# A change to a kernel

A Trainium2 kernel in Tile. Each change is traced through the code before it is run; then its result is given, and at the end why.

## The inputs

From the reference program:

~~~python
D_MODEL = 1024
BATCH = 1
SEQ = 256
DEPTH = 1
N_MIXERS = 2
EPS = 1e-6
ATT_Q_HEADS = 16
ATT_KV_HEADS = 4
ATT_GROUP = ATT_Q_HEADS // ATT_KV_HEADS
ATT_HEAD_DIM = 64
WINDOW = 128
ATT_BLOCK = 128
REL_BUCKETS = 32
REL_MAX_DIST = 128
RET_HEADS = 4
RET_QK_DIM = D_MODEL // RET_HEADS
RET_V_DIM = 2 * RET_QK_DIM
RET_CHUNK = 128
ROPE_BASE = 10000.0
FFN_HIDDEN = -(-8 * D_MODEL // (3 * 256)) * 256
DEPTH_2 = 2
GRID_W = 64
CTX_LEN = 256
LN_EPS = 1e-5
HEAD_DIM = 64
N_HEADS_A = D_MODEL // (2 * HEAD_DIM)
V_DIM = 2 * HEAD_DIM
QK_W = N_HEADS_A * 2 * HEAD_DIM
V_W = N_HEADS_A * V_DIM
ATTN_OUT = V_W
ATTN_SCALE = HEAD_DIM ** -0.5
Q_BLOCK = 128
ROPE_AXIS_PAIRS = HEAD_DIM // 4
CHUNK = 128
SGU_GROUPS = 4
SGU_W = D_MODEL // 2
SGU_GC = SGU_W // SGU_GROUPS
AB_IN = 2 * QK_W + V_W + 2 * SGU_W
AB_OUT = ATTN_OUT + SGU_W
AB_SPLITS = [QK_W, 2 * QK_W, 2 * QK_W + V_W, 2 * QK_W + V_W + SGU_W]
POOL_WINDOWS = (2, 4, 8, 16)
N_POOL_GROUPS = len(POOL_WINDOWS)
P_HEADS = 8
def setup_inputs(seed=0):
    out = dict(first_inputs(seed))
    for name, value in second_inputs(seed + 1).items():
        if name != "x":
            out[name + "_2"] = value
    return out
def setup_inputs(seed=0):
    import zlib
    import numpy as np
    out = dict(_drawn_inputs(seed))
    spreads = {}
    factors = {'att_sink': 64.0,
     'mix_norm_pre': 3.535,
     'mix_norm_post': 2.702,
     'ffn_norm_post': 3.246,
     'ada_b_2': 2.995,
     'diff_lam_2': 5.476,
     'diff_norm_g_2': 23.652,
     'sgu_ln_g_2': 22.225,
     'sgu_ln_b_2': 45.488,
     'sgu_b_2': 7.431,
     'pool_scale_2': 4.878}
    for name, (base, spread) in spreads.items():
        noise = np.random.default_rng([zlib.crc32(name.encode()), seed]).standard_normal(out[name].shape)
        drawn = base * np.exp(spread * noise) if base else spread * noise
        out[name] = __import__('jax').numpy.asarray(drawn.astype(out[name].dtype))
    for name, factor in factors.items():
        out[name] = (out[name] * factor).astype(out[name].dtype)
    return out
~~~

## The kernel

This version passes the check below. Parts that the changes do not touch are left out, as marked.

~~~python
import math
from contextlib import ExitStack
import numpy as np
import concourse.bass as bass
import concourse.tile as tile
from concourse import mybir
from concourse._compat import with_exitstack
F32 = mybir.dt.float32
F32R = mybir.dt.float32r
F16 = mybir.dt.float16
I32 = mybir.dt.int32
U32 = mybir.dt.uint32
AF = mybir.ActivationFunctionType
OP = mybir.AluOpType
AX = mybir.AxisListType.X
P = 128
D = 1024
KD = 8
NTOK = 256
FFT = 22
EPS = 1e-6
LN_EPS = 1e-5
ALPHA = 4.0 ** 0.25
LAM_INIT = 0.8 - 0.6 * math.exp(-0.3 * 0)
NEG = -3.0e38
GSC = 16384.0
PAIRS = [(a, 16 // (a + 1)) for a in range(16)]
NCAND = sum(n for _, n in PAIRS)
C_MPRE, C_MPOST, C_FPRE, C_FPOST = 0, 8, 16, 24
C_AB1, C_AB2 = 32, 80
C_LNG, C_LNB = 176, 208
C_DNG, C_SGUB, C_PSC = 240, 241, 245
NCOLS = 253
K_ID, K_REV, K_COS, K_SIN, K_CAND = 0, 128, 256, 384, 512
NK = 512 + 64
LOOK = 2
class _Weights:
    def __init__(self, plan, load, split):
        self.plan, self.load, self.split = plan, load, split
        self.raw, self.parts = {}, {}
        self.loaded = self.done = self.used = 0
    def load_to(self, n):
        while self.loaded < min(n, len(self.plan)):
            self.raw[self.loaded] = self.load(self.plan[self.loaded][1])
            self.loaded += 1
    def split_to(self, n):
        while self.done < min(n, len(self.plan)):
            self.load_to(self.done + 1)
            r = self.raw.pop(self.done)
            self.parts[self.done] = (r, None) if self.plan[self.done][2] == "raw" else self.split(
                r, self.plan[self.done][2])
            self.done += 1
            self.load_to(self.done + LOOK)
    def ahead(self, n):
        self.split_to(self.used + n)
    def use(self, key, look=LOOK):
        assert self.plan[self.used][0] == key, (self.plan[self.used][0], key)
        self.split_to(self.used + 1 + look)
        w = self.parts.pop(self.used)
        self.used += 1
        return w
def _plan(t):
# ... lines 63 to 66 left out
    p += [(("fo", k), t["ffn_out"][k], None) for k in range(FFT)]
    for g in AB_ORDER:
        p += [(("ab", g, k), t["ab_in"][g, k], None) for k in range(4)]
    p += [(("abo", k), t["ab_out"][k], None) for k in AB_OUT_ORDER]
# ... lines 71 to 76 left out
        def u(a, b):
            return [(("u", li, e), t["u"][li, e], None) for e in range(a, b)]
        def v(a, b, raw=()):
            return [(("v", li, e), t["v"][li, e], "raw" if e in raw else None) for e in range(a, b)]
        p += u(0, 112) + v(0, 16) + u(112, 128) + v(16, 64, V_RAW) + v(64, 128)
    return p
AB_ORDER = (2, 0, 6, 7, 3, 4, 1, 5)
AB_OUT_ORDER = (8, 9, 10, 11, 0, 1, 2, 3, 4, 5, 6, 7)
V_RAW = tuple(range(18, 60, 4))
@with_exitstack
def tile_two_blocks(ctx: ExitStack, tc: tile.TileContext, t: dict, taps=None):
# ... lines 88 to 90 left out
    const = ctx.enter_context(tc.tile_pool(name="const", bufs=1))
    p_t4 = ctx.enter_context(tc.tile_pool(name="t4", bufs=4))
    p_raw = ctx.enter_context(tc.tile_pool(name="raw", bufs=5))
    p_hi = ctx.enter_context(tc.tile_pool(name="hi", bufs=3))
    p_lo = ctx.enter_context(tc.tile_pool(name="lo", bufs=3))
    p_h = ctx.enter_context(tc.tile_pool(name="hT", bufs=1))
    p_big = ctx.enter_context(tc.tile_pool(name="big", bufs=7))
    p_s1 = ctx.enter_context(tc.tile_pool(name="s1", bufs=5))
    p_sm = ctx.enter_context(tc.tile_pool(name="sm", bufs=16))
    p_c8 = ctx.enter_context(tc.tile_pool(name="c8", bufs=6))
    p_pk = ctx.enter_context(tc.tile_pool(name="pk", bufs=1))
    ps_mm = ctx.enter_context(tc.tile_pool(name="mm", bufs=8, space=bass.MemoryType.PSUM))
    p_dr = ctx.enter_context(tc.tile_pool(name="dr", bufs=1, space=bass.MemoryType.DRAM))
    ctx.enter_context(tc.manual_schedule())
    adma = nc.scalar.dma_start
    vec, act, pool, pe, dma = nc.vector, nc.scalar, nc.gpsimd, nc.tensor, nc.sync.dma_start
    def tap(name, src, view=None):
        if name in taps:
            dma(out=taps[name] if view is None else view(taps[name]), in_=src)
    def tap_acc(name, acc):
        if name in taps:
            for i in range(4):
                y = s1(512)
                vec.tensor_copy(out=y, in_=acc[i])
                tap(name, y, lambda a, i=i: a[i // 2 * P:i // 2 * P + P, i % 2 * 512:i % 2 * 512 + 512])
    def mm(shape):
        n = int(np.prod(shape[1:]))
        v = ps_mm.tile([P, 512], F32, tag="mm", name="mm")[:, 0:n]
        return v.rearrange("p (a b) -> p a b", b=shape[2]) if len(shape) == 3 else v
    def t4(n=1024, dt=F32):
        b = p_t4.tile([P, 1024], F32, tag="t4", name="t4")
        return (b if dt == F32 else b.bitcast(dt))[:, 0:n]
    def s1(n=256, dt=F32):
        return p_s1.tile([P, 512], dt, tag="s1", name="s1")[:, 0:n]
    def sm(n):
        return p_sm.tile([P, 16], F32, tag="sm", name="sm")[:, 0:n]
    def c8():
        return p_c8.tile([P, 8], F32, tag="c8", name="c8")
    def big(dt=F32):
        return p_big.tile([P, 4096], dt, tag="big", name="big")
    def big_T(dt, n=16):
        b = big(dt).rearrange("p (k n) -> p k n", n=NTOK)
        return [b[:, i * n:(i + 1) * n, :] for i in range(16 // n)]
    def hT_tiles():
        return (p_h.tile([P, KD, NTOK], F32R, tag="hTh", name="hTh"),
                p_h.tile([P, KD, NTOK], F32R, tag="hTl", name="hTl"))
    def chunks_of(x):
        return [x[:, i // 2, (i % 2) * 512:(i % 2) * 512 + 512] for i in range(4)]
    def load(src):
        r = p_raw.tile([P, 1024], F32, tag="raw", name="raw")
        dma(out=r, in_=src)
        return r
    def hilo(src, hi, lo, eng=None):
        act.activation(out=hi, in_=src, func=AF.Copy)
        (eng or vec).tensor_tensor(out=lo, in0=src, in1=hi.bitcast(F32), op=OP.subtract)
    def split(r, eng):
        hi = p_hi.tile([P, 1024], F32R, tag="hi", name="hi")
        lo = p_lo.tile([P, 1024], F32R, tag="lo", name="lo")
        hilo(r, hi, lo, pool if eng == "pool" else vec)
        return hi, lo
    W = _Weights(_plan(t), load, split)
    def mm3(out, parts):
        n = len(parts)
        for i, (sh, sl, mh, ml) in enumerate(parts):
            pe.matmul(out, lhsT=sh, rhs=mh, start=(i == 0), stop=False)
            pe.matmul(out, lhsT=sh, rhs=ml, start=False, stop=False)
            pe.matmul(out, lhsT=sl, rhs=mh, start=False, stop=(i == n - 1))
    def gemm_t(out, w, hT):
        wh, wl = [x.rearrange("p (k c) -> p k c", c=P) for x in w]
        mm3(out, [(wh[:, k, :], wl[:, k, :], hT[0][:, k, :], hT[1][:, k, :]) for k in range(KD)])
# ... lines 161 to 163 left out
        for hf in halves:
# ... lines 165 to 174 left out
    TAIL = 2
    def gemm_rows(acc, sTs, keys, first=True, pumps=0):
        n = len(sTs)
        for k in range(n - TAIL):
            gemm_n(acc, sTs[k], W.use(keys[k]), first and k == 0, False)
            pump(pumps)
        return [(sTs[k], W.use(keys[k], n - k)) for k in range(n - TAIL, n)]
    def gemm_tail(acc, tail, hf):
        for i, (sT, w) in enumerate(tail):
            gemm_n(acc, sT, w, False, i == len(tail) - 1, (hf,))
    fill_q = []
    credit = [0.0]
    def fill(budget):
        credit[0] = min(credit[0] + budget, 3.0) if fill_q else 0.0
        while fill_q and credit[0] > 0:
            c, f = fill_q.pop(0)
            f()
            credit[0] -= c
    def fill_all():
        while fill_q:
            fill_q.pop(0)[1]()
    pending = []
    def pump(n):
        while n > 0 and pending:
            try:
                next(pending[0])
                n -= 1
            except StopIteration:
                pending.pop(0)
    def drain():
        pump(10 ** 6)
    mods = [const.tile([P, 48], F32, name=f"mod{i}") for i in range(4)]
    def ada(w, row, mod, bcol, chunks, group=8, loaded=None):
        chunks = list(chunks)
        nxt = None if loaded else load(w[chunks[0]])
        for i, j in enumerate(chunks):
            if loaded:
                r = loaded[i]
            else:
                r = nxt
                if i + 1 < len(chunks):
                    nxt = load(w[chunks[i + 1]])
            vec.scalar_tensor_tensor(out=r, in0=r, scalar=1.0, in1=row, op0=OP.mult, op1=OP.mult,
                                     accum_out=mod[:, j:j + 1])
            if j % group == group - 1:
                s = slice(j - group + 1, j + 1)
                vec.tensor_tensor(out=mod[:, s], in0=mod[:, s], in1=cols[:, bcol + s.start:bcol + s.stop], op=OP.add)
            yield
    def silu_row(row):
        act.activation(out=row, in_=row, func=AF.Silu)
        return row
    def row_of(col8):
        out = t4()
        for q in range(2):
            b = mm([P, 4, P])
            for i in range(4):
                pe.matmul(b[:, i, :], lhsT=col8[:, q * 4 + i:q * 4 + i + 1].to_broadcast([P, P]), rhs=ident,
                          start=True, stop=True)
            act.activation(out=out[:, q * 512:q * 512 + 512], in_=b.rearrange("p a b -> p (a b)"), func=AF.Copy)
        return out
    def row_dma(src):
        r = t4()
        dma(out=r, in_=src.partition_broadcast(P))
        return r
    def cmul(a, b):
        o = c8()
        vec.tensor_tensor(out=o, in0=a, in1=b, op=OP.mult)
        return o
    def fold(sc, sh, g=None, b=None):
        s = c8()
        if g is None:
            vec.tensor_scalar(out=s, in0=sc, scalar1=1.0, scalar2=None, op0=OP.add)
            return s, sh
        vec.scalar_tensor_tensor(out=s, in0=sc, scalar=1.0, in1=g, op0=OP.add, op1=OP.mult)
        if b is None:
            return s, sh
        o = c8()
        vec.scalar_tensor_tensor(out=o, in0=sc, scalar=1.0, in1=b, op0=OP.add, op1=OP.mult)
        vec.tensor_tensor(out=o, in0=o, in1=sh, op=OP.add)
        return s, o
    def T_banks(qs=range(4)):
        return {q: mm([P, 2, NTOK]) for q in qs}
    def T_half(bs, src, hf):
        for q, b in bs.items():
            for i in range(2):
                dc = q * 2 + i
                pe.transpose(b[:, i, hf * P:hf * P + P], src[:, hf, dc * P:dc * P + P], ident)
    def T_out(bs, sc, sh, dst, tapname=None, on_vec=(1, 3)):
        for q, b in bs.items():
            f = s1(512).rearrange("p (a b) -> p a b", b=NTOK)
            for i in range(2):
                dc = q * 2 + i
                a, o = sc[:, dc:dc + 1], sh[:, dc:dc + 1]
                if q in on_vec:
                    vec.tensor_scalar(out=f[:, i, :], in0=b[:, i, :], scalar1=a, scalar2=o, op0=OP.mult, op1=OP.add)
                else:
                    act.activation(out=f[:, i, :], in_=b[:, i, :], func=AF.Identity, scale=a, bias=o)
            if tapname:
                tap(tapname, f, lambda a, q=q: a[:, q * 2:q * 2 + 2, :])
            hilo(f, dst[0][:, q * 2:q * 2 + 2, :], dst[1][:, q * 2:q * 2 + 2, :])
    def rsqrt(out, var, eps, mul=1.0):
        n = out.shape[-1]
        v = sm(n)
        vec.tensor_scalar(out=v, in0=var, scalar1=mul, scalar2=eps, op0=OP.mult, op1=OP.add)
        pool.tensor_tensor(out=out, in0=v, in1=mhalf[:, 0:n], op=OP.pow)
    def rms_scale(chunks):
        ss = sm(2)
        for i in range(2):
            act.activation(out=s1(512), in_=chunks[i], func=AF.Square, scale=D ** -0.5, accum_out=ss[:, i:i + 1])
        v = sm(1)
        vec.scalar_tensor_tensor(out=v, in0=ss[:, 0:1], scalar=EPS, in1=ss[:, 1:2], op0=OP.add, op1=OP.add)
        r = sm(1)
        pool.tensor_tensor(out=r, in0=v, in1=mhalf[:, 0:1], op=OP.pow)
        return r
    def rms_mul(src, dst, hf, r):
        c, d = [chunks_of(z)[hf * 2:hf * 2 + 2] for z in (src, dst)]
        act.activation(out=d[0], in_=c[0], func=AF.Copy, scale=r)
        vec.tensor_scalar(out=d[1], in0=c[1], scalar1=r, scalar2=None, op0=OP.mult)
    def rms_half(src, dst, hf):
        rms_mul(src, dst, hf, rms_scale(chunks_of(src)[hf * 2:hf * 2 + 2]))
    def rms_rows(acc, row, hf):
        r = rms_scale(acc[hf * 2:hf * 2 + 2])
        y = [s1(512) for _ in range(2)]
        for i in range(2):
            vec.tensor_tensor(out=y[i], in0=acc[hf * 2 + i], in1=row[:, i * 512:i * 512 + 512], op=OP.mult)
        return y, r
    def rms_residual(yr, X, hf):
        y, r = yr
        for i, x in enumerate(chunks_of(X)[hf * 2:hf * 2 + 2]):
            vec.scalar_tensor_tensor(out=x, in0=y[i], scalar=r, in1=x, op0=OP.mult, op1=OP.add)
    def ln_stats(src):
        n = src.shape[-1]
        k = n // 512
        st_ = p_c8.tile([P, 2, 6], F32, tag="st", name="st")
        for i in range(k):
            vec.bn_stats(out=st_[:, i, :], in_=src[:, i * 512:i * 512 + 512])
        mv = sm(2)
        vec.bn_aggr(out=mv, in_=st_[:, 0:k, :])
        r = sm(1)
        rsqrt(r, mv[:, 1:2], LN_EPS)
        return mv[:, 0:1], r
    def ln_residual(acc, grow, X, n_out, hf):
        xc, nn = chunks_of(X), chunks_of(n_out)
        i = hf * 2
        for c in range(2):
            tmp = s1(512)
            vec.tensor_tensor(out=tmp, in0=acc[i + c], in1=grow[:, c * 512:c * 512 + 512], op=OP.mult)
            vec.scalar_tensor_tensor(out=xc[i + c], in0=xc[i + c], scalar=ALPHA, in1=tmp, op0=OP.mult, op1=OP.add)
        mu, r = ln_stats(X[:, hf, :])
        nb = sm(1)
        vec.scalar_tensor_tensor(out=nb, in0=mu, scalar=-1.0, in1=r, op0=OP.mult, op1=OP.mult)
        act.activation(out=nn[i + 1], in_=xc[i + 1], func=AF.Identity, scale=r, bias=nb)
        vec.tensor_scalar(out=nn[i], in0=xc[i], scalar1=r, scalar2=nb, op0=OP.mult, op1=OP.add)
    def affine(X, n, lgrow, lbrow, engines):
        for i, (xc, nn) in enumerate(zip(chunks_of(X), chunks_of(n))):
            s = slice((i % 2) * 512, (i % 2) * 512 + 512)
            e = engines[i]
            e.tensor_tensor(out=xc, in0=nn, in1=lgrow[:, s], op=OP.mult)
            e.tensor_tensor(out=xc, in0=xc, in1=lbrow[:, s], op=OP.add)
    cols = const.tile([P, NCOLS], F32, name="cols")
    kst = const.tile([P, NK], F32, name="kst")
    xn = big().rearrange("p (z s d) -> p z s d", z=2, s=2)
    X, N = xn[:, 0], xn[:, 1]
    xspill = p_dr.tile([NTOK, D], F32, name="xspill")
    crow = t4()
    dma(out=crow, in_=t["c"].partition_broadcast(P))
    mhalf = const.tile([P, 2], F32, name="mhalf")
# ... lines 342 to 349 left out
    def kv_load(k):
        dma(out=kvw[:, k * 1024:k * 1024 + 1024], in_=t["att_kv"][k])
# ... lines 352 to 360 left out
    first = ada(t["ada1"], crow, mod1, C_AB1, order, 2, early)
    next(first)
    ident = kst[:, K_ID:K_ID + P]
    rev = kst[:, K_REV:K_REV + P]
# ... lines 365 to 367 left out
    rb = const.tile([32, 16], F32, name="rb")
    sink = const.tile([P, 16], F32, name="sink")
    oh = t4(512)
    msk = t4(512)
    btab = p_dr.tile([16, 512], F32, name="btab")
# ... lines 373 to 375 left out
    adma(out=sink, in_=t["sink"].partition_broadcast(P))
    next(first)
    b = mm([P, 512])
    pe.matmul(b[0:16, :], lhsT=rb, rhs=oh[0:32, :], start=True, stop=True)
    bs = T_banks()
    for hf in range(2):
        rms_half(X, N, hf)
        T_half(bs, N, hf)
        next(first)
    vec.tensor_tensor(out=msk[0:16, :], in0=b[0:16, :], in1=msk[0:16, :], op=OP.add)
    dma(out=btab, in_=msk[0:16, :])
    hT = hT_tiles()
# ... lines 388 to 393 left out
    s1c = const.tile([P, 8], F32, name="s1c")
    for k2 in range(4):
        j = k2 * 2
        for _ in range(4):
            next(first, None)
        vec.scalar_tensor_tensor(out=s1c[:, j:j + 2], in0=mod1[:, 8 + j:10 + j], scalar=1.0,
                                 in1=cols[:, C_MPRE + j:C_MPRE + j + 2], op0=OP.add, op1=OP.mult)
        T_out({k2: bs[k2]}, s1c, mod1[:, 0:8], hT, "h1", ())
        wh, wl = split(kvw[:, k2 * 1024:k2 * 1024 + 1024], None)
        for kk in range(2):
            k = j + kk
# ... lines 405 to 418 left out
    def q_tile(j):
        b = mm([P, NTOK])
        gemm_t(b, W.use(("q", j), 1), hT)
        act.activation(out=qT[:, j, :], in_=b, func=AF.Copy, scale=0.125)
    for hf in range(2):
# ... lines 424 to 427 left out
        for hf in range(2):
# ... lines 429 to 431 left out
    for hf in range(2):
        pe.matmul(b[:, 1 - hf, :], lhsT=rev, rhs=kv[:, hf, 256:512], start=True, stop=True)
    act.activation(out=vR, in_=b, func=AF.Copy)
    pending.append(ada(t["ada1"], crow, mod1, C_AB1, range(16, 40)))
    oTh, oTl = big_T(F32R, 8)
    pT_all = big()
    pT_buf = [pT_all[:, 512 * i:512 * i + 512].rearrange("p (s q) -> p s q", q=NTOK) for i in range(8)]
    st = {}
    def a_scores(u):
# ... lines 441 to 446 left out
        for hf in range(2):
            pe.matmul(b[:, hf, :], lhsT=qT[pr, j, hf * P:hf * P + P], rhs=kT[pr, kt, :], start=True, stop=True)
        lg = s1(512).rearrange("p (s q) -> p s q", q=NTOK)
        for hf in range(2):
            vec.tensor_tensor(out=lg[:, hf, :], in0=b[:, hf, :],
                              in1=biases[head // 8][:, head % 8, P * hf:P * hf + NTOK], op=OP.add)
        m = sm(2)
        vec.tensor_reduce(out=m, in_=lg, axis=AX, op=OP.max)
        nm = sm(2)
        vec.tensor_scalar(out=nm, in0=m, scalar1=sk, scalar2=-1.0, op0=OP.max, op1=OP.mult)
        st["l", u] = lg, nm, sk
    def a_exp(u):
        lg, nm, sk = st.pop(("l", u))
        dn = sm(4)
        for hf in range(2):
            act.activation(out=lg[:, hf, :], in_=lg[:, hf, :], func=AF.Exp, bias=nm[:, hf:hf + 1],
                           accum_out=dn[:, hf:hf + 1])
        act.activation(out=dn[:, 2:4], in_=nm, func=AF.Exp, bias=sk)
        st["e", u] = lg, dn
    def a_norm(u):
        lg, dn = st.pop(("e", u))
        rc = sm(2)
        vec.tensor_tensor(out=rc, in0=dn[:, 0:2], in1=dn[:, 2:4], op=OP.add)
        vec.reciprocal(out=rc, in_=rc)
        vec.tensor_scalar(out=lg[:, 0, :], in0=lg[:, 0, :], scalar1=rc[:, 0:1], scalar2=None, op0=OP.mult)
        act.activation(out=lg[:, 1, :], in_=lg[:, 1, :], func=AF.Copy, scale=rc[:, 1:2])
        st["p", u] = lg
    def a_transpose(u):
        lg = st.pop(("p", u))
        b = mm([P, 2, NTOK])
        for s in range(2):
            for hf in range(2):
                pe.transpose(b[:, s, hf * P:hf * P + P], lg[:, hf, s * P:s * P + P], ident)
        pT = pT_buf[u % 8]
        act.activation(out=pT, in_=b, func=AF.Copy)
        st["t", u] = pT
    def a_values(u):
        j, par = divmod(u, 2)
        pT = st.pop(("t", u))
        if par == 0:
            st["o", j] = mm([P, NTOK])
        o = st["o", j]
        kvh = 2 * (j // 4) + par
        for s in range(2):
            pe.matmul(o[64 * par:64 * par + 64, :], lhsT=vR[:, s, kvh * 64:kvh * 64 + 64], rhs=pT[:, s, :],
                      start=(s == 0), stop=(s == 1))
    def a_out(j):
        hilo(st.pop(("o", j)), oTh[:, j, :], oTl[:, j, :])
    acc_o = []
    def o_tile(k):
        if k == 0:
            acc_o.extend(mm([P, 512]) for _ in range(4))
        gemm_n(acc_o, (oTh[:, k, :], oTl[:, k, :]), W.use(("o", k)), k == 0, False)
    for u in range(16 + 5):
        if u == 12:
            prow_c = cmul(mod1[:, 16:24], cols[:, C_MPOST:C_MPOST + 8])
        if 0 <= u - 1 < 16:
            a_norm(u - 1)
        if u < 16:
            a_scores(u)
        if u >= 5 and u % 2 == 1 and (u - 5) // 2 < 8:
            a_out((u - 5) // 2)
        if u % 2:
            W.ahead(2)
        if 0 <= u - 2 < 16:
            a_transpose(u - 2)
        if 0 <= u - 3 < 16:
            a_values(u - 3)
        if u < 16:
            a_exp(u)
        if u % 2 == 0 and u // 2 + 1 < 8:
            q_tile(u // 2 + 1)
        if u >= 16:
            o_tile(u - 16)
        pump(2 if u in (13, 17, 20) else 1)
    acc = acc_o
    prow = row_of(prow_c)
    tail = gemm_rows(acc, [(oTh[:, k, :], oTl[:, k, :]) for k in range(5, 8)], [("o", k) for k in range(5, 8)], False)
    bs = T_banks()
    gemm_tail(acc, tail, 0)
    gemm_tail(acc, tail, 1)
    yr = [rms_rows(acc, prow, 0)]
    rms_residual(yr[0], X, 0)
    drain()
    s2c, b2c = fold(mod1[:, 32:40], mod1[:, 24:32], cols[:, C_FPRE:C_FPRE + 8])
    yr.append(rms_rows(acc, prow, 1))
    r0 = rms_scale(chunks_of(X)[0:2])
    rms_residual(yr[1], X, 1)
    rms_mul(X, N, 0, r0)
    T_half(bs, N, 0)
    r1 = rms_scale(chunks_of(X)[2:4])
    W.ahead(1)
    rms_mul(X, N, 1, r1)
    T_half(bs, N, 1)
    W.ahead(2)
    tap("x1a", X, lambda a: a.rearrange("(s p) d -> p s d", p=P))
    hT = hT_tiles()
    T_out(bs, s2c, b2c, hT)
    cT = big_T(F32R, 8)
    CB = big()
    rp = [CB[:, 512 * i:512 + 512 * i] for i in range(4)]
    crow2 = CB[:, 2048:3072]
    ccrow = CB[:, 3072:4096]
    dma(out=ccrow, in_=t["c_ctx"].partition_broadcast(P))
    dma(out=crow2, in_=t["c_2"].partition_broadcast(P))
    for hf in range(2):
        dma(out=N[:, hf, :], in_=t["ctx"][hf * P:hf * P + P, :])
    mod2, mod3, modc = mods[1], mods[2], mods[3]
    pending.append(ada(t["ada2"][0], ccrow, modc, C_AB2, range(0, 16)))
    pending.append(ada(t["ada1"], crow, mod1, C_AB1, range(40, 48)))
    pending.append(ada(t["ada2"][0], crow2, mod2, C_AB2, range(0, 48)))
    uh, ul = big_T(F32R)[0], big_T(F32R)[0]
    uh2, ul2 = big_T(F32R, 8)
    uT = [(uh[:, j, :], ul[:, j, :]) if j < 16 else (uh2[:, j - 16, :], ul2[:, j - 16, :]) for j in range(FFT)]
    def ff_post(j, b):
        a = s1()
        act.activation(out=a, in_=b[:, 0, :], func=AF.Silu)
        u = s1()
        vec.tensor_tensor(out=u, in0=a, in1=b[:, 1, :], op=OP.mult)
        hilo(u, uT[j][0], uT[j][1])
    prev = None
    for j in range(FFT):
        b = mm([P, 2, NTOK])
        gemm_t(b[:, 0, :], W.use(("fi", j, 0)), hT)
        if j == 0:
            silu_row(ccrow)
            silu_row(crow2)
        if prev is not None:
            ff_post(*prev)
        pump(2 if j % 4 == 3 else 1)
        gemm_t(b[:, 1, :], W.use(("fi", j, 1)), hT)
        prev = (j, b)
        if j == 16:
            sc, sh = fold(modc[:, 8:16], modc[:, 0:8])
        if j >= 18:
            bs = T_banks([j - 18])
            for hf in range(2):
                T_half(bs, N, hf)
            T_out(bs, sc, sh, cT)
    ff_post(*prev)
    acc = [mm([P, 512]) for _ in range(4)]
    for k in range(FFT - 4):
        gemm_n(acc, uT[k], W.use(("fo", k)), k == 0, False)
        pump(1 if k % 4 else 0)
    prow = row_of(cmul(mod1[:, 40:48], cols[:, C_FPOST:C_FPOST + 8]))
    tail = gemm_rows(acc, uT[-4:], [("fo", k) for k in range(FFT - 4, FFT)], False, 1)
    sc, sh = fold(mod2[:, 8:16], mod2[:, 0:8])
    gemm_tail(acc, tail, 0)
    gemm_tail(acc, tail, 1)
    bs = T_banks()
    yr = rms_rows(acc, prow, 0)
    rms_residual(yr, X, 0)
    T_half(bs, X, 0)
    yr = rms_rows(acc, prow, 1)
    W.ahead(1)
    rms_residual(yr, X, 1)
    T_half(bs, X, 1)
    W.ahead(2)
    tap("block1", X, lambda a: a.rearrange("(s p) d -> p s d", p=P))
    hT = hT_tiles()
    T_out(bs, sc, sh, hT, "ab_hx")
    QB = big()
    qT = QB[:, 0:2048].rearrange("p (h n) -> p h n", n=NTOK)
    gv = QB[:, 2048:3072].rearrange("p (s c) -> p s c", c=512)
    gu = QB[:, 3072:4096].rearrange("p (s c) -> p s c", c=512)
    kT = big().rearrange("p (h n) -> p h n", n=512)
    vA = big().rearrange("p (s c) -> p s c", c=D)
    lam = const.tile([P, 4], F32, name="lam")
    def rope(o, hf):
        x3 = o.rearrange("p (g z f) -> p g z f", z=2, f=32)
        a, bb = x3[:, :, 0, :], x3[:, :, 1, :]
        cs = cosT[:, hf, 0:32].unsqueeze(1).to_broadcast([P, 8, 32])
        sn = sinT[:, hf, 0:32].unsqueeze(1).to_broadcast([P, 8, 32])
        r = t4(512)
        r3 = r.rearrange("p (g z f) -> p g z f", z=2, f=32)
        tb = s1(512).rearrange("p (z g f) -> p z g f", z=2, f=32)
        vec.tensor_tensor(out=tb[:, 0], in0=bb, in1=sn, op=OP.mult)
        vec.tensor_tensor(out=tb[:, 1], in0=a, in1=sn, op=OP.mult)
        vec.tensor_tensor(out=r3[:, :, 0, :], in0=a, in1=cs, op=OP.mult)
        vec.tensor_tensor(out=r3[:, :, 1, :], in0=bb, in1=cs, op=OP.mult)
        pool.tensor_tensor(out=r3[:, :, 0, :], in0=r3[:, :, 0, :], in1=tb[:, 0], op=OP.subtract)
        pool.tensor_tensor(out=r3[:, :, 1, :], in0=r3[:, :, 1, :], in1=tb[:, 1], op=OP.add)
        return r
    def nat_T(r, dst):
        b = mm([P, 4, P])
        for i in range(4):
            pe.transpose(b[:, i, :], r[:, i * P:i * P + P], ident)
        act.activation(out=dst, in_=b, func=AF.Copy)
    todo = []
    def do_next():
        if todo:
            todo.pop(0)()
    def ab_evac(gidx, o4):
        q4 = gidx % 2 * 4
        q5 = gidx % 2 * 512
        if gidx < 4:
            dst, off = (qT, 0) if gidx < 2 else (kT, 256)
            rs = {}
            def rot(hf):
                rs[hf] = rope(o4[hf], hf)
            def ctx_copy(hf):
                rs[2 + hf] = t4(512)
                act.activation(out=rs[2 + hf], in_=o4[2 + hf], func=AF.Copy)
            todo.append(lambda: rot(0))
            todo.append(lambda: rot(1))
            todo.append(lambda: [nat_T(rs[hf], dst[:, q4:q4 + 4, off + hf * P:off + hf * P + P]) for hf in range(2)])
            if gidx >= 2:
                todo.append(lambda: [ctx_copy(hf) for hf in range(2)])
                todo.append(lambda: [nat_T(rs[2 + hf], dst[:, q4:q4 + 4, hf * P:hf * P + P]) for hf in range(2)])
        elif gidx < 6:
            todo.insert(0, lambda: [act.activation(out=vA[:, (i + 2) % 4, q5:q5 + 512], in_=o4[i], func=AF.Copy)
                                 for i in range(4)])
        else:
            todo.append(lambda: [act.activation(out=(gu if gidx == 6 else gv)[:, hf, :], in_=o4[hf],
                                                func=AF.Gelu_apprx_tanh) for hf in range(2)])
    def ab_group(gidx, pumps=0):
        kvg = 2 <= gidx < 6
        if not kvg:
            do_next()
        o4 = [mm([P, 512]) for _ in range(4 if kvg else 2)]
        srcs = [(hT, 0, o4[0]), (hT, 1, o4[1])]
        if kvg:
            srcs = [(cT, 0, o4[2]), (cT, 1, o4[3])] + srcs
        def tile_mm(k2, w, srcs):
            wh, wl = w
            for (s, hf, o) in srcs:
                tk = slice(hf * P, hf * P + P)
                for kk in range(2):
                    k = k2 * 2 + kk
                    c = slice(kk * 512, kk * 512 + 512)
                    pe.matmul(o, lhsT=s[0][:, k, tk], rhs=wh[:, c], start=(k == 0), stop=False)
                    pe.matmul(o, lhsT=s[0][:, k, tk], rhs=wl[:, c], start=False, stop=False)
                    pe.matmul(o, lhsT=s[1][:, k, tk], rhs=wh[:, c], start=False, stop=(k == 7))
        for k2 in range(4):
            tile_mm(k2, W.use(("ab", gidx, k2)), srcs)
            for _ in range(len(srcs) // 2):
                do_next()
            pump(pumps)
        ab_evac(gidx, o4)
    def lam_prep():
        lamv = t4(256)
        dma(out=lamv, in_=t["diff_lam"].partition_broadcast(P))
        for i in range(2):
            vec.scalar_tensor_tensor(out=s1(64), in0=lamv[:, i * 128:i * 128 + 64], scalar=1.0,
                                     in1=lamv[:, i * 128 + 64:i * 128 + 128], op0=OP.mult, op1=OP.mult,
                                     accum_out=lam[:, i:i + 1])
        act.activation(out=lam[:, 0:2], in_=lam[:, 0:2], func=AF.Exp)
        vec.tensor_tensor(out=lam[:, 2:3], in0=lam[:, 0:1], in1=lam[:, 1:2], op=OP.subtract)
        vec.tensor_scalar(out=lam[:, 3:4], in0=lam[:, 2:3], scalar1=LAM_INIT, scalar2=-1.0, op0=OP.add, op1=OP.mult)
    dng = const.tile([P, 1], F32, name="dng")
    vec.tensor_scalar(out=dng, in0=cols[:, C_DNG:C_DNG + 1], scalar1=1.0 - LAM_INIT, scalar2=None, op0=OP.mult)
    c1 = big_T(F32R)[0]
    cat = {}
    for i in range(4):
        cat[i] = (c1[:, i, :], c1[:, 8 + i, :])
        cat[8 + i] = (c1[:, 4 + i, :], c1[:, 12 + i, :])
    def gate_steps():
        sws = s1(512).rearrange("p (g c) -> p g c", c=P)
        dma(out=sws, in_=t["sgu_w"])
        ln = ccrow
        dma(out=ln, in_=t["sgu_ln"].partition_broadcast(P))
        yield
        for hf in range(2):
            mu, rs = ln_stats(gv[:, hf, :])
            vec.tensor_scalar(out=gv[:, hf, :], in0=gv[:, hf, :], scalar1=mu, scalar2=rs, op0=OP.subtract, op1=OP.mult)
            pool.tensor_tensor(out=gv[:, hf, :], in0=gv[:, hf, :], in1=ln[:, 0:512], op=OP.mult)
            pool.tensor_tensor(out=gv[:, hf, :], in0=gv[:, hf, :], in1=ln[:, 512:1024], op=OP.add)
        yield
        for hf in range(2):
            b = mm([P, 4, P])
            for g in range(4):
                pe.matmul(b[:, g, :], lhsT=sws[:, g, :], rhs=gv[:, hf, g * P:g * P + P], start=True, stop=True)
            for g in range(4):
                vec.scalar_tensor_tensor(out=gu[:, hf, g * P:g * P + P], in0=b[:, g, :],
                                         scalar=cols[:, C_SGUB + g:C_SGUB + g + 1],
                                         in1=gu[:, hf, g * P:g * P + P], op0=OP.add, op1=OP.mult)
            yield
        for g2 in range(2):
            b = mm([P, 2, NTOK])
            for i in range(2):
                g = g2 * 2 + i
                for hf in range(2):
                    pe.transpose(b[:, i, hf * P:hf * P + P], gu[:, hf, g * P:g * P + P], ident)
            s = slice(4 + g2 * 2, 6 + g2 * 2)
            hilo(b, c1[:, s, :], c1[:, 8 + s.start:8 + s.stop, :])
            yield
    while len(pending) > 1:
        pump(1)
    pending.append(ada(t["ada2"][1], crow2, mod3, C_AB2 + 48, range(0, 8)))
    for gidx, pumps in zip(AB_ORDER, (2, 0, 1, 1, 2, 2, 1, 2)):
        ab_group(gidx, pumps)
        if gidx == 7:
            gate = gate_steps()
            todo.extend([lambda: next(gate, None)] * 6)
    lam_prep()
    while todo:
        do_next()
    drain()
    def d_scores(u):
        h, hf = divmod(u, 2)
        e2 = t4()
        e = [e2[:, 0:512], e2[:, 512:1024]]
        ms, bk = [], []
        for m in range(2):
            b = mm([P, 512])
            pr = slice(64 * m, 64 * m + 64)
            pe.matmul(b, lhsT=qT[pr, h, hf * P:hf * P + P], rhs=kT[pr, h, :], start=True, stop=True)
            bk.append(b)
        mx = sm(2)
        for m in range(2):
            vec.tensor_reduce(out=mx[:, m:m + 1], in_=bk[m], axis=AX, op=OP.max)
        vec.tensor_scalar(out=mx, in0=mx, scalar1=-0.125, scalar2=None, op0=OP.mult)
        st["s", u] = e, bk, mx
    def d_exp(u):
        e, bk, mx = st.pop(("s", u))
        dn = sm(2)
        for m in range(2):
            act.activation(out=e[m], in_=bk[m], func=AF.Exp, bias=mx[:, m:m + 1], scale=0.125,
                           accum_out=dn[:, m:m + 1])
        st["e", u] = e, dn
    def d_mix(u):
        e, dn = st.pop(("e", u))
        rc = sm(2)
        vec.reciprocal(out=rc, in_=dn)
        vec.tensor_tensor(out=rc[:, 1:2], in0=rc[:, 1:2], in1=lam[:, 3:4], op=OP.mult)
        vec.tensor_scalar(out=e[1], in0=e[1], scalar1=rc[:, 1:2], scalar2=None, op0=OP.mult)
        vec.scalar_tensor_tensor(out=e[0], in0=e[0], scalar=rc[:, 0:1], in1=e[1], op0=OP.mult, op1=OP.add)
        st["p", u] = e[0]
    def d_transpose(u):
        p = st.pop(("p", u))
        b = mm([P, 4, P])
        for s in range(4):
            pe.transpose(b[:, s, :], p[:, s * P:s * P + P], ident)
        aT = rp[u % 4].rearrange("p (s q) -> p s q", q=P)
        act.activation(out=aT, in_=b, func=AF.Copy)
        st["t", u] = aT
    def d_values(u):
        h, hf = divmod(u, 2)
        aT = st.pop(("t", u))
        if hf == 0:
            st["o", h] = mm([P, 4, P])
        ob = st["o", h]
        for s in range(4):
            pe.matmul(ob[:, hf, :], lhsT=aT[:, s, :], rhs=vA[:, s, h * P:h * P + P], start=(s == 0), stop=(s == 3))
    def d_rms(h):
        ob = st["o", h]
        ss = sm(2)
        jk = s1()
        for z in range(2):
            act.activation(out=jk[:, 0:P], in_=ob[:, z, :], func=AF.Square, accum_out=ss[:, z:z + 1])
        r = sm(2)
        rsqrt(r, ss, LN_EPS, 1.0 / P)
        st["r", h] = r
    def d_on(h):
        ob, r = st["o", h], st.pop(("r", h))
        on = s1()
        for z in range(2):
            vec.tensor_scalar(out=on[:, z * P:z * P + P], in0=ob[:, z, :], scalar1=r[:, z:z + 1], scalar2=None,
                              op0=OP.mult)
        st["n", h] = on
    def d_out(h):
        on = st.pop(("n", h))
        b = st.pop(("o", h)).rearrange("p a b -> p (a b)")[:, 256:512]
        for z in range(2):
            pe.transpose(b[:, z * P:z * P + P], on[:, z * P:z * P + P], ident)
        f = s1()
        vec.tensor_scalar(out=f, in0=b, scalar1=dng, scalar2=None, op0=OP.mult)
        hilo(f, cat[h][0], cat[h][1])
    acc = None
    c2 = big_T(F32R)[0]
    for i in range(4):
        cat[4 + i] = (c2[:, i, :], c2[:, 4 + i, :])
    ab_out = list(AB_OUT_ORDER)
    for u in range(16 + 7):
        if u == 16:
            grow = row_of(mod2[:, 16:24])
        if u < 16:
            d_scores(u)
        if 0 <= u - 1 < 16:
            d_mix(u - 1)
        if u < 16:
            d_exp(u)
        for _ in range((2, 2, 2, 1, 1, 1, 1)[u - 16] if u >= 16 else 0):
            if acc is None:
                acc = [mm([P, 512]) for _ in range(4)]
            k = ab_out.pop(0)
            gemm_n(acc, cat[k], W.use(("abo", k)), k == 8, False)
        if 0 <= u - 2 < 16:
            d_transpose(u - 2)
        if 0 <= u - 3 < 16:
            d_values(u - 3)
        if u >= 5 and u % 2 == 1 and (u - 5) // 2 < 8:
            d_on((u - 5) // 2)
        if u >= 4 and u % 2 == 0 and (u - 4) // 2 < 8:
            d_rms((u - 4) // 2)
        if u >= 6 and u % 2 == 0 and (u - 6) // 2 < 8:
            d_out((u - 6) // 2)
    tail = gemm_rows(acc, [cat[k] for k in ab_out], [("abo", k) for k in ab_out], False)
    iota4 = const.tile([P, P, 4], F16, name="iota4")
    iota_f = s1(512)
    dma(out=iota_f, in_=t["iota"])
    vec.tensor_copy(out=iota4, in_=iota_f.rearrange("p (i n) -> p i n", n=4))
    def peer(li, hT, mod, before_a, ada_next):
        A = {}
        qhb, scr = big(), big()
        qh = qhb.rearrange("p (g n) -> p g n", n=NTOK)
        sc_ = scr.rearrange("p (s g k) -> p s g k", g=16, k=P)
        keys = []
        for i in range(2):
            kt_ = t4()
            dma(out=kt_, in_=t["keys"][li][:, i * 1024:i * 1024 + 1024])
            keys.append(kt_.rearrange("p (g k) -> p g k", k=P))
        top_t = t4()
        tv = top_t[:, 0:512].rearrange("p (r k) -> p r k", k=16)
        ti = top_t[:, 512:1024].bitcast(U32).rearrange("p (r k) -> p r k", k=16)
        tops = {}
        pk16 = p_pk.tile([P, 4, NTOK], F16, tag="pk16", name="pk16")
        def grp(g):
            return A[g].rearrange("p (i n) -> p i n", n=NTOK)
        def q_group(g):
            b = mm([P, NTOK])
            gemm_t(b, W.use(("wq", li, g)), hT)
            return b
        def q_evac(g, b):
            act.activation(out=qh[:, g, :], in_=b, func=AF.Copy)
        def s_group(g):
            b = mm([P, 2, P])
            for hf in range(2):
                pe.matmul(b[:, hf, :], lhsT=qh[:, g, hf * P:hf * P + P], rhs=keys[g // 8][:, g % 8, :],
                          start=True, stop=True)
            act.activation(out=sc_[:, :, g, :], in_=b, func=AF.Copy)
            fill_q.append((2.1, lambda: top16([(sc_[:, hf, g, :], tv[:, hf * 16 + g, :], ti[:, hf * 16 + g, :])
                                               for hf in range(2)])))
        def top16(rows):
            for o in (0, 8):
                for s, v, i in rows:
                    vec.max(out=v[:, o:o + 8], in_=s)
                for s, v, i in rows:
                    vec.max_index(out=i[:, o:o + 8], in_max=v[:, o:o + 8], in_values=s)
                if o == 0:
                    for s, v, i in rows:
                        vec.match_replace(out=s, in_to_replace=v[:, 0:8], in_values=s, imm_value=NEG)
        cs = qhb[:, 512:512 + 16 * NCAND].rearrange("p (h c) -> p h c", c=NCAND)
        ci = qhb[:, 1536:1536 + 16 * NCAND].rearrange("p (h c) -> p h c", c=NCAND)
        bpf = qhb[:, 2560:2816].rearrange("p (h k) -> p h k", k=16)
        idx = qhb[:, 2816:3072]
        i12 = qhb[:, 3072:3584]
        gt = qhb[:, 3584:3840].rearrange("p (h k) -> p h k", k=16)
        def cands(part):
            tv4 = tv.rearrange("p (h z) k -> p h z k", z=2)
            tif = qhb[:, 0:512]
            ti4 = tif.rearrange("p (h z k) -> p h z k", z=2, k=16)
            if part == 0:
                tops["b"] = t4()
                vec.tensor_copy(out=tif, in_=ti.rearrange("p r k -> p (r k)"))
                vec.tensor_scalar(out=ti4[:, :, 0, :], in0=ti4[:, :, 0, :], scalar1=float(P), scalar2=None, op0=OP.mult)
            dst, src, eng = ((cs, tv4, vec), (ci, ti4, pool))[part]
            off = 0
            for a in range(9):
                n = PAIRS[a][1] if a < 8 else 8
                x, y = ((src[:, :, 1, 0:n], src[:, :, 0, a:a + 1]) if a < 8 else (src[:, :, 0, 8:16], src[:, :, 1, 0:1]))
                eng.tensor_tensor(out=dst[:, :, off:off + n], in0=x, in1=y.to_broadcast([P, 16, n]), op=OP.add)
                off += n
        def bs_bp():
            b = tops["b"]
            return (b[:, 0:256].rearrange("p (h k) -> p h k", k=16),
                    b[:, 256:512].bitcast(U32).rearrange("p (h k) -> p h k", k=16))
        def best(h):
            bs, bp = bs_bp()
            top16([(cs[:, i, :], bs[:, i, :], bp[:, i, :]) for i in (h, h + 1)])
        def eq_of(h):
            o = (h % 4) * 800
            return scr[:, o:o + 800].rearrange("p (k c) -> p k c", c=NCAND)
        def pick_eq(h):
            bs, bp = bs_bp()
            if h == 0:
                vec.tensor_copy(out=bpf, in_=bp)
            eq = eq_of(h)
            vec.tensor_tensor(out=eq, in0=bpf[:, h, :].unsqueeze(2).to_broadcast([P, 16, NCAND]),
                              in1=cand_iota.unsqueeze(1).to_broadcast([P, 16, NCAND]), op=OP.is_equal)
            pool.tensor_tensor(out=eq, in0=eq, in1=ci[:, h, :].unsqueeze(1).to_broadcast([P, 16, NCAND]), op=OP.mult)
        def pick_sum(h):
            vec.tensor_reduce(out=idx[:, h * 16:h * 16 + 16], in_=eq_of(h), axis=AX, op=OP.add)
        def gates():
            bs, bp = bs_bp()
            vec.tensor_tensor(out=gt, in0=bs, in1=bs[:, :, 0:1].to_broadcast([P, 16, 16]), op=OP.subtract)
            act.activation(out=gt, in_=gt, func=AF.Exp)
        def decode():
# ... lines 935 to 941 left out
            dn = sm(16)
            vec.tensor_reduce(out=dn, in_=gt, axis=AX, op=OP.add)
            vec.reciprocal(out=dn, in_=dn)
            vec.scalar_tensor_tensor(out=gt, in0=gt, scalar=GSC, in1=dn.unsqueeze(2).to_broadcast([P, 16, 16]),
                                     op0=OP.mult, op1=OP.mult)
        def picks_T():
            for q, src in enumerate([i12[:, 0:256], i12[:, 256:512], gt.rearrange("p h k -> p (h k)")]):
                b = mm([P, NTOK])
                for hf in range(2):
                    pe.transpose(b[:, hf * P:hf * P + P], src[:, hf * P:hf * P + P], ident)
                act.activation(out=pk16[:, q, :], in_=b, func=AF.Copy)
                if q == 2:
                    vec.tensor_tensor(out=pk16[:, 3, :], in0=b, in1=pk16[:, 2, :], op=OP.subtract)
        def queue_topk():
            fill_q.append((2.0, lambda: cands(0)))
            fill_q.append((0.5, lambda: cands(1)))
            for h in range(0, 16, 2):
                fill_q.append((1.4, lambda h=h: best(h)))
            fill_q.append((0.3, gates))
            for h in range(18):
                fill_q.append((1.8, lambda h=h: [h < 16 and pick_eq(h), h >= 2 and pick_sum(h - 2)]))
            fill_q.append((2.5, decode))
            fill_q.append((0.5, picks_T))
        held = {}
        def g_hot(c, n0):
            sl = slice(n0, n0 + 8)
            def v(q):
                return pk16[:, q, sl].rearrange("p (a n) -> p a n", n=4).unsqueeze(2)
# ... lines 970 to 981 left out
        def g_mm(c, n0):
            o2, oh_, ol_ = held.pop(("hot", n0))
            b = mm([P, 8, 64])
            for n in range(8):
                a, m = divmod(n, 4)
                pe.matmul(b[:, n, :], lhsT=o2[:, a, :, m], rhs=oh_[:, a, :, m], start=True, stop=False)
                pe.matmul(b[:, n, :], lhsT=o2[:, a, :, m], rhs=ol_[:, a, :, m], start=False, stop=True)
            held["g", n0] = b
        def g_mult(c, n0):
            b = held.pop(("g", n0))
            for gg in range(4):
                ag = grp(c * 4 + gg)[:, :, n0:n0 + 8]
                vec.scalar_tensor_tensor(out=ag, in0=b[:, :, gg * 16:gg * 16 + 16].rearrange("p n i -> p i n"),
                                         scalar=1.0 / GSC, in1=ag, op0=OP.mult, op1=OP.mult)
        def queue_g(c):
            def step(i):
                if i >= 1 and i <= 32:
                    g_mm(c, (i - 1) * 8)
                if i < 32:
                    g_hot(c, i * 8)
                if i >= 2:
                    g_mult(c, (i - 2) * 8)
            for i in range(34):
                fill_q.append((1.9, lambda i=i: step(i)))
        a_post = []
        def a_tile(e):
            w = W.use(("u", li, e))
            if e % 2 == 0:
                held["a"] = mm([P, 2, NTOK])
            gemm_t(held["a"][:, e % 2, :], w, hT)
            while a_post:
                a_post.pop(0)()
            if e % 2 == 1:
                g, o, b = e // 16, (e % 16) - 1, held.pop("a")
                if g not in A:
                    A[g] = big()
                a_post.append(lambda: act.activation(out=grp(g)[:, o:o + 2, :], in_=b, func=AF.Gelu_apprx_tanh))
        def a_flush():
            while a_post:
                a_post.pop(0)()
        def w_pair(e2):
            w = grp(e2 // 8)[:, (e2 % 8) * 2:(e2 % 8) * 2 + 2, :]
            wh = s1(512, F32R).rearrange("p (a n) -> p a n", n=NTOK)
            wl = s1(512, F32R).rearrange("p (a n) -> p a n", n=NTOK)
            hilo(w, wh, wl)
            held["w", e2] = wh, wl
        def v_tile(e, nxt=True):
# ... lines 1029 to 1037 left out
            if nxt and e % 2 == 0 and e + 2 < P:
                held_next.append(e // 2 + 1)
            if e < P - TAIL:
                gemm_n(acc, sT, w, e == 0, False)
                if e % 2 == 0 and held_next:
                    w_pair(held_next.pop())
            else:
                tail.append((sT, w))
        held_next, tail = [], []
        prev = None
# ... lines 1048 to 1070 left out
        if ada_next is not None:
            pending.append(ada_next())
        for e in range(16):
            v_tile(e, e < 14)
            pump(e % 2)
        for e in range(112, 128):
            a_tile(e)
            pump(e % 2)
        a_flush()
        queue_g(1)
# ... lines 1081 to 1084 left out
        for e in range(64, 128):
# ... lines 1086 to 1092 left out
            if e < 112:
                pump(1)
        return acc, xn, grow, tail
    def layer_tail(li, acc, tail, grow, mod, xn, after, ada_next=None):
# ... lines 1097 to 1104 left out
        for hf in range(2):
# ... lines 1106 to 1110 left out
        def before_a():
            affine(X, n, *rows, [pool] * 4)
            dma(out=xspill.rearrange("(s p) d -> p s d", p=P), in_=X)
        acc, xn, grow, tail = peer(li, hT, mod, before_a, ada_next)
# ... lines 1115 to 1119 left out
        for hf in range(2):
# ... lines 1121 to 1123 left out
    def crow_next():
        row = row_dma(t["c_2"])
        silu_row(row)
        yield from ada(t["ada2"][1], row, mod3, C_AB2 + 48, range(8, 48))
    banks = {}
    def to_pool(hf, n):
        if hf == 0:
            banks.update(T_banks())
        T_half(banks, n, hf)
        W.ahead(1 + hf)
    xn, rows = layer_tail(0, acc, tail, grow, mod2, xn, to_pool, crow_next)
    X, N = xn[:, 0], xn[:, 1]
# ... lines 1136 to 1140 left out
    PB = big()
# ... lines 1142 to 1148 left out
    tail = gemm_rows(acc, [(hT[0][:, k, :], hT[1][:, k, :]) for k in range(8)], [("pi", k) for k in range(8)])
    affine(X, N, *rows, [pool] * 4)
    gemm_tail(acc, tail, 0)
    gemm_tail(acc, tail, 1)
    act.activation(out=zc[0], in_=acc[0], func=AF.Copy)
    vec.tensor_copy(out=zc[1], in_=acc[1])
    mb = [mm([P, 2, NTOK]) for _ in range(4)]
    act.activation(out=zc[2], in_=acc[2], func=AF.Copy)
    vec.tensor_copy(out=zc[3], in_=acc[3])
# ... lines 1158 to 1167 left out
    for q in range(2):
        wh, wl = [x.rearrange("p (g k e) -> p g k e", k=2, e=NTOK) for x in W.use(("pg", q))]
        for gg in range(2):
            g = q * 2 + gg
            b = mm([P, 2, NTOK])
            for et in range(2):
                es = slice(et * P, et * P + P)
                mm3(b[:, et, :], [(wh[:, gg, k, es], wl[:, gg, k, es], mTh[:, g * 2 + k, :], mTl[:, g * 2 + k, :])
                                  for k in range(2)])
            gb.append((g, b))
    for g, b in gb:
        f = s1(512).rearrange("p (a n) -> p a n", n=NTOK)
# ... lines 1180 to 1185 left out
    tail = gemm_rows(acc, [(gTh[:, k, :], gTl[:, k, :]) for k in range(8)], [("po", k) for k in range(8)])
    xn, rows = layer_tail(1, acc, tail, grow, mod3, xn, lambda hf, n: None)
    X, N = xn[:, 0], xn[:, 1]
    affine(X, N, *rows, [vec, vec, pool, vec])
    for i, xc in enumerate(chunks_of(X)):
        dma(out=t["out"][i // 2 * P:i // 2 * P + P, i % 2 * 512:i % 2 * 512 + 512], in_=xc)
def _t5_bucket(rel):
    n = np.abs(rel)
    nf = np.maximum(n, 1).astype(np.float32)
    large = 8 + (np.log(nf / np.float32(8)) / np.float32(math.log(128 / 8)) * np.float32(8)).astype(np.int32)
    large = np.minimum(large, 15)
    return np.where(rel > 0, 16, 0) + np.where(n < 8, n, large)
def _shape_constants():
# ... lines 1199 to 1203 left out
    col = np.tile(np.arange(64, dtype=f), 4)
# ... lines 1205 to 1222 left out
    iota = np.tile(np.repeat(np.arange(P), 4).astype(f), (P, 1))
    return {"iota": iota, "kst": kst, "relhot": relhot, "band": band}
def _layout(i):
    def tT(w, n):
        return w.reshape(KD, P, n, P).transpose(2, 1, 0, 3).reshape(n, P, 1024)
    def colv(v):
        return v.reshape(-1, P).T
# ... lines 1230 to 1262 left out
def kernel(**inputs):
# ... lines 1264 to 1268 left out
    for name, a in arrays.items():
        t[name] = nc.dram_tensor(f"in_{name}_dram", a.shape, mybir.dt.from_np(a.dtype), kind="ExternalInput").ap()
    t["out"] = nc.dram_tensor("out_0_dram", (NTOK, D), F32, kind="ExternalOutput").ap()
# ... lines 1272 to 1276 left out
~~~

## The check

Each version is built for the chip and then run in the instruction-level simulator with its race detector on. The run must end, and the outputs must be finite and agree with the reference within bounds. A version can fail by a data race, a semaphore race, a deadlock, NaN or inf, wrong values, a read of memory that it has not written, or a refusal by the build. The simulator fills memory that was never written with NaN and refuses most reads of bytes that still belong to an earlier tile. Tile gives a tile its slot at its first write; tiles of one tag take their slots in the order in which the code first writes them, while other ready work may be reordered; a deadlock over slots is found when the kernel is built.

## Change 1, to the kernel above

~~~diff
--- before.py
+++ after.py
@@ -649,7 +649,8 @@
                 act.activation(out=rs[2 + hf], in_=o4[2 + hf], func=AF.Copy)
             todo.append(lambda: rot(0))
             todo.append(lambda: rot(1))
-            todo.append(lambda: [nat_T(rs[hf], dst[:, q4:q4 + 4, off + hf * P:off + hf * P + P]) for hf in range(2)])
+            todo.append(lambda: nat_T(rs[0], dst[:, q4:q4 + 4, off:off + P]))
+            todo.append(lambda: nat_T(rs[1], dst[:, q4:q4 + 4, off + P:off + 2 * P]))
             if gidx >= 2:
                 todo.append(lambda: [ctx_copy(hf) for hf in range(2)])
                 todo.append(lambda: [nat_T(rs[2 + hf], dst[:, q4:q4 + 4, hf * P:hf * P + P]) for hf in range(2)])
@@ -681,7 +682,7 @@
             tile_mm(k2, W.use(("ab", gidx, k2)), srcs)
             for _ in range(len(srcs) // 2):
                 do_next()
-            pump(pumps)
+            pump(int((k2 + 1) * pumps) - int(k2 * pumps))
         ab_evac(gidx, o4)
     def lam_prep():
         lamv = t4(256)
@@ -709,8 +710,9 @@
         for hf in range(2):
             mu, rs = ln_stats(gv[:, hf, :])
             vec.tensor_scalar(out=gv[:, hf, :], in0=gv[:, hf, :], scalar1=mu, scalar2=rs, op0=OP.subtract, op1=OP.mult)
-            pool.tensor_tensor(out=gv[:, hf, :], in0=gv[:, hf, :], in1=ln[:, 0:512], op=OP.mult)
-            pool.tensor_tensor(out=gv[:, hf, :], in0=gv[:, hf, :], in1=ln[:, 512:1024], op=OP.add)
+            vec.tensor_tensor(out=gv[:, hf, :], in0=gv[:, hf, :], in1=ln[:, 0:512], op=OP.mult)
+            vec.tensor_tensor(out=gv[:, hf, :], in0=gv[:, hf, :], in1=ln[:, 512:1024], op=OP.add)
+            yield
         yield
         for hf in range(2):
             b = mm([P, 4, P])
@@ -733,11 +735,11 @@
     while len(pending) > 1:
         pump(1)
     pending.append(ada(t["ada2"][1], crow2, mod3, C_AB2 + 48, range(0, 8)))
-    for gidx, pumps in zip(AB_ORDER, (2, 0, 1, 1, 2, 2, 1, 2)):
+    for gidx, pumps in zip(AB_ORDER, (1, .5, .5, .5, 2, 2, .5, 2)):
         ab_group(gidx, pumps)
         if gidx == 7:
             gate = gate_steps()
-            todo.extend([lambda: next(gate, None)] * 6)
+            todo.extend([lambda: next(gate, None)] * 8)
     lam_prep()
     while todo:
         do_next()
~~~

### Trace

1. The hunks in order.
 - Hunk 1, `ab_evac`: the single todo item that ran `nat_T` for both halves becomes two items. It touches tag "mm" (one bank each), the t4 tiles `rs[0]` and `rs[1]`, and `qT` or `kT`.
 - Hunk 2, `ab_group`: `pump(pumps)` becomes `pump(int((k2 + 1) * pumps) - int(k2 * pumps))`. It touches the ada stream and the "raw" slots.
 - Hunk 3, `gate_steps`: two `pool` operations on `gv` move to `vec`, and a `yield` is added inside the hf loop.
 - Hunk 4: the pump tuple changes, and the gate gets 8 todo entries where it had 6.

2. Indices of hunk 1. For hf = 0 the old slice was `off + 0 : off + 128`, and the new one is `off:off + P`. For hf = 1 the old one was `off + 128 : off + 256`, and the new one is `off + P:off + 2 * P`. These are equal. The names `rs`, `dst`, `q4` and `off` are local to one `ab_evac` call, so a later group cannot rebind them. `rs[0]` and `rs[1]` are filled by the two `rot` items ahead of them in the list. The values are right.

3. Pump arithmetic. With .5, k2 = 0..3 gives int(.5)-0 = 0, 1-0 = 1, 1-1 = 0, 2-1 = 1, which are integers. With 1 it gives 1 each, with 2 it gives 2 each. The total is 4+2+2+2+8+8+2+8 = 36, where it was 44. Whatever remains is finished by `drain()` before `d_scores`, and that comes before `row_of(mod2[:, 16:24])` reads the modulation. Each ada keeps one `nxt` raw tile in flight, as before, beside the `LOOK = 2` weight loads, in 5 raw slots. No lack of data follows.

4. Gate generator length. Yields now: 1 after the DMAs, 2 in the hf loop, 1 after it, 2 for the matmul halves, 2 for the transposes, 8 in all. Eight `next` calls reach the last yield, and all the code before it runs. Is the gate complete, then? Yes: `hilo` for g2 = 1 belongs to call 8.

5. Operands of the moved operations. `gv` and `ln` are SBUF views in F32, which `vec` can read and write. `ln` is `ccrow`, filled by the DMA of call 1; its earlier use as the ada row for `modc` has ended, because the `pump` calls in the `for j in range(FFT)` loop finish that stream. The Vector engine needs a wait for a read after its own write; Tile generates it from the tracked accesses. No race arises.

6. Todo schedule by hand. A kv group makes 8 `do_next` calls, 2 per k2; another group makes 1 before its banks and 4 inside. The order is 2, 0, 6, 7, 3, 4, 1, 5.
 - Group 2: the list is empty. It ends with R0, R1, T0, T1, C, TC.
 - Group 0: runs R0, then R1, T0, T1, C. TC is left and R0', R1', T0', T1' are appended.
 - Group 6: TC first, then the four. Its gelu is appended.
 - Group 7: gelu6 first. The list becomes gelu7, g1 to g8.
 - Group 3: 8 calls run gelu7, g1 | g2, g3 | g4, g5 | g6, g7. g8 is left over.
 In the old code this was gelu7 and 6 gate calls, 7 items, so group 3 emptied the list.

7. Banks up to there. Group 0, at its T0: group 2 has o4[2] and o4[3] live, group 0 has 2, `nat_T` 1: five. Group 3 at g5: its own 4 plus 1 for `b`. `mm` has 8 buffers of one bank. These places fit.

8. After group 3, `ab_evac` appends R0, R1, T0, T1, C, TC behind g8. All four of group 3's banks are still unread: R0 frees o4[0], R1 frees o4[1], C frees o4[2] and o4[3]. Group 4 is a kv group, so `if not kvg` makes no early call, and `tile_mm(0, ...)` writes `o4[2]`, `o4[3]`, `o4[0]`, `o4[1]`. That is 4 + 4 = 8 banks. The first `do_next` is now g8: `b = mm([P, 2, NTOK])`, a ninth tile.
 In the old code the first two calls here were R0 and R1, so two banks were free before the `nat_T` pair wrote: exactly 8.

9. Can g8's tile get a bank in some other way? Group 4's banks stay open until its k = 7 matmuls, which come after g8 on TensorE. Group 3's need R0, R1 or C. R0 is the next item; its reads are `vec.tensor_tensor(out=tb[:, 0], in0=bb, ...)` and three more on o4[0]. Ahead of these on `vec`, g8 places the subtract of `hilo(b, c1[:, s, :], ...)`, which reads `b` after the transposes. C's copies on `act` likewise stand behind g8's `act.activation` on `b`.

10. The cycle: `pe.transpose` into `b` waits for a bank; the bank waits for R0 on VectorE; R0 stands behind the subtract; the subtract waits for the transpose. The Trainium skill's PSUM page gives VectorE and ScalarE as strict FIFO queues. Could R0 be moved ahead of the subtract? It has no data dependence on `b`, so a free scheduler could do it, but `tc.manual_schedule()` is entered, which points to the written order. That is the one doubt, and it concerns the builder.

11. Remaining places. The `sws` tile, tag "s1", lives from g1 to g6 inside group 3. No rope item lies between, and 5 slots suffice. For t4, `rs[0]` and `rs[1]` are freed by T0 and T1 before C takes two more. In group 4 the remaining items would be R0, R1, T0, T1, C, TC, 7 with g8, within 8 calls. Groups 1 and 5 then start as before. `lam_prep` takes one t4 with none held. The hidden lines of `gemm_n` do not bear on this.

12. Weighing. Numbers, shapes, operands and the ada stream hold. The one fault is the leftover g8: a ninth tile of an 8-bank tag, asked for before any of the eight can be released in written order. It is met when slots are assigned at build time. The forecast is a deadlock over PSUM slots; a pass remains possible only if R0 is scheduled ahead of g8.

Verdict before the run: it deadlocks (chance of passing: 10 in 100).

### Result

The version deadlocked.

~~~text
DeadlockException: Deadlock detected!
Tile mm_4224 (needed by I-4225, InstMatmult from kernel.py::731) is waiting for a slot of tag 'mm' (without tag= or offset=, a tile's tag is its name) of pool 'mm' (bufs=8); all of that tag's slots are held by mm_3989, mm_3990, mm_3991, mm_3992, mm_4190, mm_4191, mm_4192, mm_4193.
Tile raw_4249 (needed by I-4250, InstDMACopy from kernel.py::141) is waiting for a slot of tag 'raw' (without tag= or offset=, a tile's tag is its name) of pool 'raw' (bufs=5); all of that tag's slots are held by raw_4142, raw_4187, raw_4198, raw_4239, raw_4242.
If the tiles on a line above must be live at the same time, raise bufs= for their tag or give some of them another tag.
  line 1274, in kernel: with tile.TileContext(nc) as tc:
~~~

## Trying a fix

Step 8 found it: `mm_4224` is g8's bank, `mm_3989` to `mm_3992` are group 3's and `mm_4190` to `mm_4193` group 4's. `raw_4249` waits behind that stall. Step 4's two adjacent yields make g4 an empty call, so dropping the outer one leaves seven calls.

~~~diff
--- before.py
+++ after.py
@@ -714,5 +714,4 @@
             vec.tensor_tensor(out=gv[:, hf, :], in0=gv[:, hf, :], in1=ln[:, 512:1024], op=OP.add)
             yield
-        yield
         for hf in range(2):
             b = mm([P, 4, P])
@@ -740,5 +739,5 @@
         if gidx == 7:
             gate = gate_steps()
-            todo.extend([lambda: next(gate, None)] * 8)
+            todo.extend([lambda: next(gate, None)] * 7)
     lam_prep()
     while todo:
~~~

Seven yields match seven entries, and group 3's eight calls run gelu7 and the whole gate. Group 4 then opens with R0 and R1, which release two of eight banks before T0 and T1 ask for two. Groups 1 and 5 need fewer banks. The raw queue keeps moving once VectorE does. Remaining risk: the split transposes or slower pumping could hide a second fault over t4 or raw slots, but the printed counts fit. Chance of passing: 90 in 100.

The patched version passed the check.

The run confirms the count: with seven gate calls group 3 empties the list, no slot cycle is left, and the values agree; the patched version was not run on a chip. This cures the fault and gives up only the empty call g4. By the code, dropping the outer `yield` while keeping 8 entries would also seem to fit, since the eighth `next(gate, None)` would do nothing; that was not run. No hunk was tested alone.

## Why change 1 failed

The rule, from the code and the message: the live "mm" tiles may not exceed 8 before the item that frees one. Before the change, gelu7 and six gate calls made seven items for group 3's eight `do_next()` calls, so group 4 always opened with `rot(0)` and `rot(1)`. Queuing 7 while keeping both yields would lose the g2 = 1 transposes (not run).

On a chip. The build stops while the instructions are being ordered, so no program exists and nothing reaches a chip.

The trace in hindsight. The trace's forecast of a deadlock was right. Steps 6 and 8 decided it. The recount of yields (8), pumps (36 against 44) and banks agrees with the code. Step 10 rested on a guess that `tc.manual_schedule()` keeps the written order; the result fits it, since `rot(0)` was not moved ahead of g8. The pass of the patched version shows no second fault. Steps 2 to 5 cleared the slices, pumps and moved `vec` operations, all of which the patched version keeps. Step 4 counted the yields but did not remark that one of the calls was empty, which is where the room for the repair lay.

To carry over. When a change adds steps to a work list that is emptied by a fixed number of calls inside bank-holding groups, count items against calls group by group. If one is left over, check whether it takes a bank ahead of the items that free the previous group's.
